# A change to a kernel

A Trainium2 kernel in Tile for eight cores. Each change is traced through the code before it is run; then its result is given, and at the end why.

## The inputs

From the reference program:

~~~python
D_MODEL = 2048
BATCH = 1
SEQ = 256
DEPTH = 1
DIFF_HEADS = 8
DIFF_QK_DIM = 64
DIFF_V_DIM = 2 * DIFF_QK_DIM
DIFF_DIM = DIFF_HEADS * DIFF_V_DIM
Q_BLOCK = 128
RWKV_HEADS = 16
RWKV_HEAD_DIM = 64
RWKV_DIM = RWKV_HEADS * RWKV_HEAD_DIM
DECAY_LORA = 64
AAA_LORA = 64
GATE_LORA = 160
RWKV_IN = 3 * RWKV_DIM + 2 * DECAY_LORA + 2 * AAA_LORA + GATE_LORA
N_MEM = 256
MEM_HEADS = 4
MEM_HEAD_DIM = 256
MEM_DIM = MEM_HEADS * MEM_HEAD_DIM
N_BRANCH = 3
BRANCH_DIM = 1024
D_FF = 5632
CONV_WIDTH = 3
N_IN = 3 * DIFF_DIM + RWKV_IN + MEM_DIM + N_BRANCH * D_MODEL
NORM_EPS = 1e-6
LNX_EPS = 64e-5
kernel_name = "hybrid_diffattn_rwkv7_memxattn_convglu_encoder"
_first_inputs = setup_float32
_narrow_inputs = setup_float32
~~~

The reference program's inputs, by name, type and shape, before any split over the cores:

~~~text
x: bfloat16 [1, 256, 2048]
mem: bfloat16 [1, 256, 2048]
attn_norm_g: bfloat16 [1, 2048]
w_in: bfloat16 [1, 2048, 13728]
diff_qk_g: bfloat16 [1, 2, 2, 64]
diff_lambda: bfloat16 [1, 4, 64]
diff_subln_g: bfloat16 [1, 128]
rwkv_mu: bfloat16 [1, 2, 3488]
rwkv_w0: bfloat16 [1, 2, 1024]
rwkv_w2: bfloat16 [1, 2, 64, 1024]
rwkv_a0: bfloat16 [1, 2, 1024]
rwkv_a2: bfloat16 [1, 2, 64, 1024]
rwkv_g2: bfloat16 [1, 160, 1024]
rwkv_k_k: bfloat16 [1, 1024]
rwkv_k_a: bfloat16 [1, 1024]
rwkv_r_k: bfloat16 [1, 16, 64]
rwkv_lnx_g: bfloat16 [1, 1024]
rwkv_lnx_b: bfloat16 [1, 1024]
mem_norm_g: bfloat16 [1, 2048]
w_mem_kv: bfloat16 [1, 2048, 2048]
mem_qk_g: bfloat16 [1, 2, 256]
w_branch: bfloat16 [1, 3, 1024, 2048]
w_out: bfloat16 [1, 2048, 2048]
ffn_norm_g: bfloat16 [1, 2048]
w_ffn_up: bfloat16 [1, 2048, 11264]
ffn_conv_w: bfloat16 [1, 3, 5632]
ffn_conv_b: bfloat16 [1, 5632]
w_ffn_down: bfloat16 [1, 5632, 2048]
~~~

## The kernel

This version passes the check below. Parts that the changes do not touch are left out, as marked.

~~~python
import numpy as np
import ml_dtypes
from concourse import mybir, bass
BF = mybir.dt.bfloat16
F32 = mybir.dt.float32
AF = mybir.ActivationFunctionType
OP = mybir.AluOpType
AX = mybir.AxisListType
ALL8 = ("core_a", "core_b", "hbm")
GROUPS = [list(range(8))]
DECAY = float(np.exp(-0.5))
def input_shard_spec():
    return {
        "rwkv_w0": (None, None, ALL8),
        "rwkv_w2": (None, None, None, ALL8),
        "rwkv_a0": (None, None, ALL8),
        "rwkv_a2": (None, None, None, ALL8),
        "rwkv_g2": (None, None, ALL8),
        "rwkv_k_k": (None, ALL8),
        "rwkv_k_a": (None, ALL8),
        "rwkv_r_k": (None, ALL8, None),
        "rwkv_lnx_g": (None, ALL8),
# ... lines 23 to 29 left out
def _consts():
    p = np.arange(128)
    cols = {}
# ... lines 33 to 51 left out
    cols["ma16"] = cols["ma"] * np.tile(b16, (1, 2))
# ... lines 53 to 55 left out
    cols["scan"] = np.tile(np.concatenate([(tt % 64 != 0), (tt % 64 != 63)])[None], (128, 1)).astype(float)
# ... lines 57 to 62 left out
def kernel(tc, ins, outs):
# ... lines 64 to 76 left out
    ENG = mybir.EngineType
    es = contextlib.ExitStack()
    with es:
        wp = es.enter_context(tc.sbuf_pool(name="wp", bufs=1))
        kp = es.enter_context(tc.sbuf_pool(name="kp", bufs=1))
        pp = es.enter_context(tc.psum_pool(name="pp", bufs=1))
        def w4(shape, name, dt=BF):
            return wp.tile(shape, dt, tag="w4", bufs=11, name=name)
        def w8(shape, name, dt=BF):
            return wp.tile(shape, dt, tag="w8", bufs=9, name=name)
        def T(shape, name, dt=BF):
            return kp.tile(shape, dt, name=name)
        def E1(shape, name, dt=BF):
            return kp.tile(shape, dt, tag="e1", bufs=7, name=name)
        def E2(shape, name, dt=BF):
            return kp.tile(shape, dt, tag="e2", bufs=6, name=name)
        def scr(shape, name, dt=F32, bufs=4):
            return kp.tile(shape, dt, tag="scr", bufs=bufs, name=name)
        def t8(nm):
            return kp.tile([128, 8, 64], BF, tag="t1", bufs=17, name=nm)
        def ps(tag, shape, name, dt=F32):
            return pp.tile(shape, dt, tag=tag, bufs={"pj": 2, "at": 2, "rw": 4}[tag], name=name)
        def lora_off(pid):
            o = pid * 64 - ((pid + 2) // 8) * 32 - ((pid + 1) // 8) * 64
            return o.with_bounds(min_val=0, max_val=352)
        hist = []
        def wdma(o, i, after=None):
            ins_ = nc.sync.dma_start(out=o, in_=i)
            if after is not None:
                tc.add_manual_dep(
# ... lines 107 to 111 left out
            if len(hist) >= 3:
                tc.add_manual_dep(
# ... lines 114 to 119 left out
        def wsplit(o, i, n=2):
            k = o.shape[1]
            st = k // n
            for q in range(n):
                wdma(o[:, q * st : (q + 1) * st], i[:, q * st : (q + 1) * st])
        V, S, G, TE = nc.vector, nc.scalar, nc.gpsimd, nc.tensor
# ... lines 126 to 128 left out
        def C(n, lo=0, hi=None):
            o, w = coff[n]
            return cb[:, o + lo : o + (w if hi is None else hi)]
# ... lines 132 to 155 left out
        def prow(name, grp, srcs, eng=None):
            t_ = {"A": rA, "B": rB, "C": rC}[grp]
            pcol[name] = (grp, cnt[grp])
            for src in srcs:
                n_, w_ = src.shape
                (eng or G).dma_start(out=t_[cnt[grp] : cnt[grp] + n_, 0:w_], in_=src)
                cnt[grp] += n_
        wl = w4([128, 16, 64], "w_lora")
        wdma(wl[:], win[:, :, bass.ds(lora_off(pid_s) + 6144, 64)])
        wr = {}
        def wload(nm, src, w=128):
            wr[nm] = (w4 if w == 128 else w8)([128, 16, w], "w_" + nm)
            wsplit(wr[nm], src)
        def wcol(c0):
            return win[:, :, bass.ds(pid_s * 128 + c0, 128)]
# ... lines 171 to 191 left out
        def wgload(n):
            wg[n] = w8([128, 16, 256], f"wg{n}")
            wsplit(wg[n], win[:, :, bass.ds(pid_s * 256 + 7584 + 2048 * n, 256)])
# ... lines 195 to 203 left out
        def PCV(a_, i):
            o_ = (2 + 5 * a_ + i if i < 5 else 17 + a_) if a_ < 3 else 20 + i
            return pfC[:, o_ : o_ + 1]
# ... lines 207 to 235 left out
        G.memset(mhalf[:], -0.5)
        def newton(ss, n, scale, eps, nm, tok=None):
            v = T([128, n], nm + "_v", F32)
            y_ = T([128, n], nm + "_y", F32)
            if tok is None:
                V.tensor_scalar(v[:], ss, scale, eps, op0=OP.mult, op1=OP.add if eps > 1e-20 else OP.max)
            else:
                V.scalar_tensor_tensor(v[:], ss, scale, tok[0], op0=OP.mult, op1=OP.mult)
                G.tensor_scalar(v[:], v[:], eps, None, op0=OP.add)
            G.tensor_tensor(y_[:], v[:], mhalf[:, 0:n], op=OP.pow)
            if tok is not None:
                G.tensor_tensor(y_[:], y_[:], tok[1], op=OP.mult)
            return y_
        def rowsum(po_, sq, nh):
            o_, _ = coff["bones"]
            r_ = C("ones", 0, 1) if nh == 1 else cb[:, o_ : o_ + 128 : 64]
            TE.matmul(po_, sq, r_, start=True, stop=True)
        def bcast(po_, col):
            TE.matmul(po_, col.broadcast_to([128, 128]), identf[:], start=True, stop=True)
        def bcast_heads(po_, cols, nm):
            ex = T([128, 4, 64], nm + "_ex", F32)
            V.tensor_copy(ex[:], cols.unsqueeze(2).broadcast_to([128, 4, 64]))
            for i in range(2):
                TE.matmul(
                    po_[:, 128 * i : 128 * i + 128], ex[:, 2 * i : 2 * i + 2, :].rearrange("p a b -> p (a b)"),
                    identf[:], start=True, stop=True,
                )
        def bc2(ap):
            return ap.unsqueeze(1).broadcast_to([128, 2, 256])
        def proj(po, w, c0, n, act_t):
            for kt in range(16):
                TE.matmul(po, w[:, kt, c0 : c0 + n], act_t[:, kt, :], start=kt == 0, stop=kt == 15)
        def send(cc, sem, dst, src, pat="R p f -> S p R f"):
            inc = cc.remote_dma_broadcast_einops(dst, src, remote_sem=sem, repeat=pat)
            cc.wait_inc(sem, inc, acquire=[dst])
# ... lines 271 to 274 left out
        for b_ in pbuf:
            V.memset(b_[:, 0:1], 0.0)
            V.memset(b_[:, 257:258], 0.0)
        prg = ps("at", [128, 16], "prg", BF)
        TE.transpose(prg[:], rg[:], cb[0:16, 0:16])
        ga_f = T([128, 16], "ga_f", F32)
# ... lines 281 to 310 left out
        def xraw_part(kg):
            act(xraw[:, 4 * kg : 4 * kg + 4, :], xpt[kg][:, :, bass.ds(half_a * 128, 128)], AF.Copy)
        for kg in range(2):
            xraw_part(kg)
        po = ps("pj", [128, 256], "po_l")
        proj(po[0:64, :], wl, 0, 64, xg)
        prA = ps("at", [128, 16], "prA", BF)
        TE.transpose(prA[:], rA[:], cb[0:16, 0:16])
        pbc = ps("at", [128, 256], "x_pbc")
# ... lines 320 to 326 left out
        def PF(n, i=0, w=1):
            grp, o = pcol[n]
            return {"A": pfA, "B": pfB, "C": pfC}[grp][:, o + i : o + i + w]
# ... lines 330 to 333 left out
        def mixa(po, n, c0_, bi):
            pb = pbuf[bi]
            V.tensor_tensor(pb[0:n, 1:257], po, rb_x[0:n, :], op=OP.mult)
            t_ = scr([128, 256], "mixt")
            act(t_[0:n], pb[0:n, 1:257], AF.Copy, scale=c0_)
            return pb, t_
        def mixb(dst, pbt, n, m0_, m1_):
            pb, t_ = pbt
            V.scalar_tensor_tensor(t_[0:n], pb[0:n, 0:256], m0_, t_[0:n], op0=OP.mult, op1=OP.add)
            V.scalar_tensor_tensor(dst, pb[0:n, 2:258], m1_, t_[0:n], op0=OP.mult, op1=OP.add)
        def mix(dst, po, n, m0_, m1_, c0_, bi):
            mixb(dst, mixa(po, n, c0_, bi), n, m0_, m1_)
# ... lines 346 to 367 left out
        def lam1():
            lpr = T([128, 2, 64], "lpr", F32)
            l4 = lamt[:].rearrange("p (a b c) -> p a b c", a=2, b=2)
            V.tensor_tensor(lpr[:], l4[:, :, 0, :], l4[:, :, 1, :], op=OP.mult)
            V.reduce_sum(lsum[:], lpr[:], axis=AX.X)
        def lam2():
            act(lsum[:], lsum[:], AF.Exp)
        def lam3():
            V.tensor_tensor(nlam[:], lsum[:, 1:2], lsum[:, 0:1], op=OP.subtract)
            V.tensor_scalar(nlam[:], nlam[:], -0.2, None, op0=OP.add)
            V.tensor_scalar(C("dist"), C("dist"), slope[:], None, op0=OP.mult)
        def lo4(dst, raw, g_, hi):
            lt = kp.tile([128, 4, 128], F32, tag="lt", bufs=1, name="lt")
            G.tensor_tensor(lt[:], raw, g_.unsqueeze(2).broadcast_to([128, 4, 128]), op=OP.mult)
            G.tensor_tensor(dst, lt[:], hi, op=OP.subtract)
        def xqs():
            for kg in range(4):
                s4 = slice(4 * kg, 4 * kg + 4)
                lo4(xql[:, s4, :], xraw[:, s4, :], ga_b[:, s4], xq[:, s4, :])
        pok = ps("pj", [128, 256], "po_k")
        proj(pok[:], wr["k"], 0, 128, xg)
        mk_ = mixa(pok[:], 128, muc[:, 2:3], 1)
# ... lines 390 to 395 left out
        act(ksq[:], kkr[:], AF.Square)
        por = ps("pj", [128, 256], "po_r")
        proj(por[:], wr["r"], 0, 128, xg)
        mr_ = mixa(por[:], 128, muc[:, 1:2], 0)
        pk = ps("at", [128, 2, 2], "pk")
        for i in range(2):
            rowsum(pk[:, i, :], ksq[:, 128 * i : 128 * i + 128], 2)
        pov = ps("pj", [128, 256], "po_v")
        def vproj(h_):
            for kt in range(8 * h_, 8 * h_ + 8):
                TE.matmul(pov[:], wr["v"][:, kt, :], xg[:, kt, :], start=kt == 0, stop=kt == 15)
        vproj(0)
        rT = T([128, 256], "t_r")
        mixb(rT[:], mr_, 128, pfA[:, 1:2], pfA[:, 5:6])
        H, L = [], []
        tok = {}
        st_ = {"pj": 0, "t": 32.5}
        LAT = {0: 0.0, 1: 1.0, 2: 1.7, 3: 2.8, 6: 5.0, 8: 5.0}
        AVAIL = {"w_dq": 33.0, "w_dk": 37.0, "w_dv": 40.0, "w_mt": 41.6, "w_mq": 44.8, "wg0": 48.0, "w_mk": 51.2, "w_mv": 54.4, "wg2": 57.6, "wg1": 60.8}
        def ready(pre):
            return all((tok.get(p, 1e9) if p not in AVAIL else AVAIL[p]) <= st_["t"] for p in pre)
        def HP(f, pre=(), opens=False, done=None, grp=None, dur=1.05):
            H.append((f, pre, opens, done, grp, dur))
        def LC(*steps):
            L.append([list(steps), 0.0])
        def F(n=1, dt=1.1):
            st_["t"] += dt
            t0 = st_["t"]
            for _ in range(n):
                held = set()
                for i, (f, pre, opens, done, grp, dur) in enumerate(H):
                    if grp not in held and ready(pre) and not (opens and st_["pj"] >= 2):
                        H.pop(i)
                        st_["pj"] += 1 if opens else 0
                        f()
                        st_["t"] += dur
                        if done:
                            tok[done] = st_["t"]
                        break
                    if grp is not None:
                        held.add(grp)
                ran = 0
                for c in L:
                    if ran < 2 and not st_.get("noL") and c[0] and c[1] <= st_["t"] and ready(c[0][0][1]):
                        f, pre, done, wait = c[0].pop(0)
                        f()
                        c[1] = st_["t"] + LAT[wait]
                        if done:
                            tok[done] = c[1]
                        ran += 1
            st_["t"] = max(st_["t"], t0 + 0.7)
        def left():
            return bool(H) or any(c[0] for c in L)
        def mm_pieces(name, shape, mms, step, pre=(), dur=1.05, pres=None):
            for a in range(0, len(mms), step):
                def run(a=a):
                    if a == 0:
                        st_[name] = ps("pj", shape, name)
                    for i in range(a, min(a + step, len(mms))):
                        o_, l_, r_, st, sp = mms[i]
                        TE.matmul(o_(st_[name]), l_, r_, start=st, stop=sp)
                HP(run, pre + ((pres(a),) if pres else ()), a == 0, name if a + step >= len(mms) else None, name, dur)
        def closes(f):
            def g():
                f()
                st_["pj"] -= 1
            return g
        mg_ = w4([128, 16, 128], "mg")
        lo = w4([128, 16, 128], "lo")
        raw = w4([128, 16, 128], "raw")
        mss = T([128, 4], "mss", F32)
        def mtr(kg):
            pt = ps("at", [128, 8, 128], "mpt", BF)
            for j in range(8):
                kt = 8 * kg + j
                TE.transpose(pt[:, j, :], mt[:, 128 * kt : 128 * kt + 128], ident)
            act(raw[:, 8 * kg : 8 * kg + 8, :], pt[:], AF.Copy)
        def mhi(kg):
            s4 = slice(4 * kg, 4 * kg + 4)
            V.tensor_tensor(
                mg_[:, s4, :], raw[:, s4, :], gm_b[:, s4].unsqueeze(2).broadcast_to([128, 4, 128]), op=OP.mult
            )
            if kg < 2:
                lo4(lo[:, s4, :], raw[:, s4, :], gm_b[:, s4], mg_[:, s4, :])
        def mlo(kg):
            for kt in range(2 * kg + 8, 2 * kg + 10):
                V.scalar_tensor_tensor(
                    lo[:, kt, :], raw[:, kt, :], PF("gm", kt), mg_[:, kt, :], op0=OP.mult, op1=OP.subtract
                )
        wb, wo_l = {}, []
        def late_loads():
            wgload(2)
            wgload(1)
            for n in (0, 2, 1):
                wb[n] = w4([128, 8, 256], f"wb{n}")
                wdma(wb[n][:], ins["w_branch"][0, n].rearrange("(k p) n -> p k n", p=128))
            wo_l.append(w8([128, 16, 256], "wo"))
            wsplit(wo_l[0], ins["w_out"][0].rearrange("(k p) n -> p k n", p=128))
            wdma(xres[:], x0[:, bass.ds(pid_s * 256, 256)].rearrange("(t p) d -> p t d", p=128))
        og, mgt, kv, box = [], [], [], {}
        def open1():
            kv.append(w8([128, 8, 2, 128], "kng", F32))
            kv.append(w4([128, 8, 256], "vg"))
            og[:] = [w4([128, 8, 256], f"og{n}") for n in range(3)]
            box["col1"] = tc.collective(
                replica_groups=GROUPS, shared_outs=[og[0][:], og[1][:], og[2][:], kv[0][:], kv[1][:]], sems=5
            )
            box["c1"] = box["col1"].__enter__()
        def msq(q):
            sq = scr([128, 512], "msq", BF)
            act(sq[:], mt[:, 512 * q : 512 * q + 512], AF.Square, accum_out=mss[:, q : q + 1])
        def k0():
            ms2 = T([128, 1], "ms2", F32)
            V.reduce_sum(ms2[:], mss[:], axis=AX.X)
            st_["rs_m"] = newton(ms2[:], 1, 1.0 / 2048, 1e-6, "rsm")
            r2 = T([128, 1], "rsm2", F32)
            G.tensor_tensor(r2[:], st_["rs_m"][:], st_["rs_m"][:], op=OP.mult)
            st_["rsm2"] = r2
        LC(*[(lambda q=q: msq(q), ("w_mt",), None, 1) for q in range(4)], (k0, (), "k0", 2))
        LC(*[(lambda kg=kg: mhi(kg), (f"mtr{kg // 2}", "prb"), f"mhi{kg}", 1) for kg in range(4)], *[(lambda kg=kg: mlo(kg), (), "mlo" if kg == 3 else None, 1) for kg in range(4)])
        mm_pieces("pqk", [128, 2, 256], [
            ((lambda po, a_=a_: po[:, a_, :]), wr[nm][:, kt, :], xg[:, kt, :], kt == 0, kt == 15)
            for a_, nm in enumerate(("dq", "dk")) for kt in range(16)], 8, pres=lambda a: ("w_dq", "w_dk")[a // 16])
        LC((lambda: late_loads(), ("mhi3",), None, 1))
        dqf = T([128, 3, 256], "dqf", F32)
        dqz, dkn = dqf[:, 0:2, :], dqf[:, 2, :]
        G.memset(dqz, 0.0)
        def d1():
            pqk = st_["pqk"]
            dsq = scr([128, 2, 256], "dsq", BF)
            act(dsq[:], pqk[:], AF.Square)
            for m in range(2):
                s = slice(64 * m, 64 * m + 64)
                act(dqz[s, m, :], pqk[s, 0, :], AF.Copy, scale=gq8[s])
            st_["dsq"] = dsq
        gq8 = T([128, 1], "gq8", F32)
        sub8 = T([128, 1], "sub8", F32)
        LC((lam1, (), None, 2), (lam2, (), None, 2), (lam3, (), "lam", 1))
        mqf = T([128, 4], "mqf", F32)
        gfh = T([128, 2], "gfh", F32)
        def d2():
            pss = ps("at", [128, 4, 2], "pss")
            for a_ in range(2):
                for i in range(2):
                    rowsum(pss[:, 2 * a_ + i, :], st_["dsq"][:, a_, 128 * i : 128 * i + 128], 2)
            tk = T([128, 2, 8], "dtok", F32)
            for i, src in enumerate((rsx2, rs_x)):
                V.tensor_copy(
                    tk[:, i, :].rearrange("p (a i m) -> p a i m", a=2, i=2),
                    src[:].unsqueeze(1).unsqueeze(3).broadcast_to([128, 2, 2, 2]),
                )
            st_["drs"] = newton(pss[:].rearrange("p a b -> p (a b)"), 8, 1.0 / 64, 1e-6, "drs", (tk[:, 0, :], tk[:, 1, :]))
        def d3():
            pdk = ps("at", [128, 256], "pdk")
            bcast_heads(pdk, st_["drs"][:, 4:8], "drs")
            tk_ = scr([128, 256], "dktmp")
            act(tk_[:], st_["pqk"][:, 1, :], AF.Copy, scale=PF("dqk", 1))
            V.tensor_tensor(dkn, tk_[:], pdk[:], op=OP.mult)
        LC((d1, ("pqk", "prb"), None, 1), (d2, (), None, 3), (closes(d3), (), "dqk", 2))
        for kg in range(2):
            HP(lambda kg=kg: mtr(kg), ("w_mt",), done=f"mtr{kg}", dur=0.6)
        mm_pieces("pvv", [128, 2, 128], [
            ((lambda po, i=i: po[:, i, :]), xg[:, kt, 128 * i : 128 * i + 128], wr["dv"][:, kt, :], kt == 0, kt == 15)
            for i in range(2) for kt in range(16)], 16, ("w_dv",))
        dv = T([128, 2, 128], "dv")
        def dv1():
            for i in range(2):
                act(dv[:, i, :], st_["pvv"][:, i, :], AF.Copy, scale=rs_x[:, i : i + 1])
        LC((closes(dv1), ("pvv",), "dv", 1))
        mm_pieces("pmq", [128, 2, 128], [
            ((lambda po, fh=fh: po[:, fh, :]), wr["mq"][:, kt, 128 * fh : 128 * fh + 128], (xq, xql)[q][:, kt, :],
             q == 0 and kt == 0, q == 1 and kt == 15)
            for fh in range(2) for q in range(2) for kt in range(16)], 16, ("xq", "w_mq"))
        mqn = T([128, 2, 128], "mqn", F32)
        def q1():
            sq = scr([128, 2, 128], "mqsq", BF)
            act(sq[:], st_["pmq"][:], AF.Square)
            for fh in range(2):
                act(mqn[:, fh, :], st_["pmq"][:, fh, :], AF.Copy, scale=mqf[:, fh : fh + 1])
            st_["mqsq"] = sq
        def q2():
            pmr = ps("at", [128, 1], "pmr2")
            for fh in range(2):
                TE.matmul(pmr[:], st_["mqsq"][:, fh, :], C("ones", 0, 1), start=fh == 0, stop=fh == 1)
            st_["mrq"] = newton(pmr[:], 1, 1.0 / 256, 1e-6, "mrq", (rsq_x[:, 1:2], rsq_x[:, 0:1]))
        LC((closes(q1), ("pmq",), None, 1), (q2, (), "mq", 3))
        tgt = T([128, 3, 2, 256], "tgt")
        def gate_e(n, j):
            z_ = scr([128, 256], "zg")
            V.tensor_tensor(z_[:], st_[f"pg{n}{j}"][:], rb_x[:], op=OP.mult)
            act(tgt[:, n, j, :], z_[:], AF.Tanh, scale=0.5)
        def gates(n):
            for j in range(2):
                for a in range(2):
                    def run(n=n, j=j, a=a):
                        if a == 0:
                            st_[f"pg{n}{j}"] = ps("pj", [128, 256], "pgate")
                        for kt in range(8 * a, 8 * a + 8):
                            TE.matmul(st_[f"pg{n}{j}"][:], wg[n][:, kt, 128 * j : 128 * j + 128], xg[:, kt, :], start=kt == 0, stop=kt == 15)
                    HP(run, (f"wg{n}",), a == 0, f"pg{n}{j}" if a else None, f"pg{n}{j}")
                LC((closes(lambda n=n, j=j: gate_e(n, j)), (f"pg{n}{j}",), f"tg{n}{j}", 1))
        mm_pieces("pmk", [128, 2, 128], [
            ((lambda po, fh=fh: po[:, fh, :]), wr["mk"][:, kt, 128 * fh : 128 * fh + 128], (mg_, lo)[q][:, kt, :],
             q == 0 and kt == 0, q == 1 and kt == 15)
            for fh in range(2) for q in range(2) for kt in range(16)], 16, ("mhi3", "w_mk"), pres=lambda a: "mlo" if a // 16 % 2 else "mhi3")
        def k1():
            sq = scr([128, 2, 128], "mksq", BF)
            act(sq[:], st_["pmk"][:], AF.Square)
            tk_ = scr([128, 2, 128], "mktmp")
            for fh in range(2):
                act(tk_[:, fh, :], st_["pmk"][:, fh, :], AF.Copy, scale=mqf[:, 2 + fh : 3 + fh])
            st_["mksq"], st_["mkt"] = sq, tk_
        def k2():
            pmr = ps("at", [128, 1], "pmr")
            for fh in range(2):
                TE.matmul(pmr[:], st_["mksq"][:, fh, :], C("ones", 0, 1), start=fh == 0, stop=fh == 1)
            st_["mrk"] = newton(pmr[:], 1, 1.0 / 256, 1e-6, "mrk", (st_["rsm2"][:], st_["rs_m"][:]))
        knl = T([128, 2, 128], "knl", F32)
        def k3():
            pmb = ps("at", [128, 128], "pmb")
            bcast(pmb[:], st_["mrk"][:])
            V.tensor_tensor(knl[:], st_["mkt"][:], pmb[:].unsqueeze(1).broadcast_to([128, 2, 128]), op=OP.mult)
            send(box["c1"], box["c1"].sems[3], kv[0][:].rearrange("p r a t -> p r (a t)"), knl[:].rearrange("p a t -> p (a t)"))
        LC((closes(k1), ("pmk", "k0"), None, 1), (k2, (), None, 3), (k3, ("open1",), "mk", 6))
        mm_pieces("pmv", [128, 256], [
            ((lambda po: po[:]), mg_[:, kt, :], wr["mv"][:, kt, :], kt == 0, kt == 15) for kt in range(16)], 8, ("mhi3", "w_mv"))
        mvl = T([128, 256], "mvl")
        def mv1():
            act(mvl[:], st_["pmv"][:], AF.Copy, scale=st_["rs_m"][:])
            send(box["c1"], box["c1"].sems[4], kv[1][:], mvl[:])
        LC((closes(mv1), ("pmv", "k0", "open1"), "mv", 6))
        LC((lambda: open1(), ("mhi3",), "open1", 0))
        aT = E1([128, 2, 256], "aT")
        def da1(qt):
            p_ = ps("at", [128, 2, 256], "pss2")
            for m in range(2):
                TE.matmul(p_[:, m, :], dqz[:, m, 128 * qt : 128 * qt + 128], dkn, start=True, stop=True)
            st_[f"pss2{qt}"] = p_
        def da2(qt):
            sb = scr([128, 2, 256], "dsb")
            drs = st_["drs"]
            for m in range(2):
                V.scalar_tensor_tensor(
                    sb[:, m, :], st_[f"pss2{qt}"][:, m, :], drs[:, 2 * qt + m : 2 * qt + m + 1], sd[:, qt, :], op0=OP.mult, op1=OP.add
                )
            mx = T([128, 6], f"dmx{qt}", F32)
            V.reduce_max(mx[:, 0:2], sb[:], axis=AX.X)
            V.tensor_scalar(mx[:, 0:2], mx[:, 0:2], -1.0, None, op0=OP.mult)
            e_ = scr([128, 2, 256], "de")
            for m in range(2):
                act(e_[:, m, :], sb[:, m, :], AF.Exp, bias=mx[:, m : m + 1], accum_out=mx[:, 2 + m : 3 + m])
            st_[f"de{qt}"], st_[f"dmx{qt}"] = e_, mx
        def da3(qt):
            e_, mx = st_[f"de{qt}"], st_[f"dmx{qt}"]
            V.reciprocal(mx[:, 4:6], mx[:, 2:4])
            V.tensor_tensor(mx[:, 5:6], mx[:, 5:6], nlam[:], op=OP.mult)
            V.tensor_scalar(e_[:, 0, :], e_[:, 0, :], mx[:, 4:5], None, op0=OP.mult)
            at_ = kp.tile([128, 256], BF, tag="ap", bufs=2, name=f"at_{qt}")
            V.scalar_tensor_tensor(at_[:], e_[:, 1, :], mx[:, 5:6], e_[:, 0, :], op0=OP.mult, op1=OP.add)
            st_[f"at{qt}"] = at_
        def da4(qt):
            pT = ps("at", [128, 2, 128], "paT", BF)
            for kt in range(2):
                TE.transpose(pT[:, kt, :], st_[f"at{qt}"][:, 128 * kt : 128 * kt + 128], ident)
            act(aT[:, :, 128 * qt : 128 * qt + 128], pT[:], AF.Copy)
        def da5():
            pod = ps("at", [128, 256], "pod")
            for kt in range(2):
                TE.matmul(pod[:], dv[:, kt, :], aT[:, kt, :], start=kt == 0, stop=kt == 1)
            osq = scr([128, 256], "osq", BF)
            act(osq[:], pod[:], AF.Square)
            od = scr([128, 256], "od")
            act(od[:], pod[:], AF.Copy, scale=sub8[:])
            st_["od"], st_["osq"] = od, osq
        def da6():
            pos = ps("at", [128, 2], "pos")
            for i in range(2):
                rowsum(pos[:, i : i + 1], st_["osq"][:, 128 * i : 128 * i + 128], 1)
            st_["orr"] = newton(pos[:], 2, 1.0 / 128, 1e-6, "orr")
        o_df = T([128, 256], "o_df")
        def da7():
            ors = ps("at", [128, 256], "ors")
            for i in range(2):
                bcast(ors[:, 128 * i : 128 * i + 128], st_["orr"][:, i : i + 1])
            V.tensor_tensor(o_df[:], st_["od"][:], ors[:], op=OP.mult)
            send(box["c1"], box["c1"].sems[0], og[0][:], o_df[:])
        for qt in range(2):
            LC(*[(lambda f=f, qt=qt: f(qt), ("dqk", "lam"), t_, w) for f, w, t_ in ((da1, 1, None), (da2, 3, None), (da3, 2, None), (da4, 1, f"aT{qt}"))])
        LC((da5, ("dv", "aT0", "aT1"), None, 1), (da6, (), None, 3), (da7, ("open1",), "og0", 8))
        pair_t = (pid_t // 2) * 2
        def ma1():
            p_ = ps("at", [128, 256], "pms2")
            for fh in range(2):
                TE.matmul(
                    p_[:].rearrange("p (a b) -> p a b", a=2), mqn[:, fh, :], kv[0][:, bass.ds(pair_t, 2), fh, :],
                    start=fh == 0, stop=fh == 1,
                )
            mx = T([128, 3], "mmx", F32)
            V.reduce_max(mx[:, 0:1], p_[:], axis=AX.X)
            V.tensor_scalar(mx[:, 0:1], mx[:, 0:1], st_["mrq"][:], -1.0, op0=OP.mult, op1=OP.mult)
            e_ = scr([128, 256], "me")
            act(e_[:], p_[:], AF.Exp, scale=st_["mrq"][:], bias=mx[:, 0:1], accum_out=mx[:, 1:2])
            st_["me"], st_["mmx"] = e_, mx
        def ma2():
            mx = st_["mmx"]
            V.reciprocal(mx[:, 2:3], mx[:, 1:2])
            pr_ = kp.tile([128, 256], BF, tag="ap", bufs=2, name="mpr")
            V.tensor_scalar(pr_[:], st_["me"][:], mx[:, 2:3], None, op0=OP.mult)
            st_["mpr"] = pr_
        pair_a = (pid_a // 2) * 2
        mv = T([128, 2, 256], "mv")
        def ma3():
            act(mv[:], kv[1][:, bass.ds(pair_a, 2), :], AF.Copy)
            pT = ps("at", [128, 2, 128], "pmT", BF)
            for kt in range(2):
                TE.transpose(pT[:, kt, :], st_["mpr"][:, 128 * kt : 128 * kt + 128], ident)
            mT = T([128, 2, 128], "mT")
            act(mT[:], pT[:], AF.Copy)
            st_["mT"] = mT
        def ma4():
            pom = ps("at", [128, 2, 128], "pom")
            for fh in range(2):
                for kt in range(2):
                    TE.matmul(pom[:, fh, :], mv[:, kt, 128 * fh : 128 * fh + 128], st_["mT"][:, kt, :], start=kt == 0, stop=kt == 1)
            o_mm = T([128, 256], "o_mm")
            act(o_mm[:], pom[:].rearrange("p a b -> p (a b)"), AF.Copy)
            send(box["c1"], box["c1"].sems[2], og[2][:], o_mm[:])
        LC((ma1, ("mk", "mq"), None, 3), (ma2, (), None, 2), (ma3, ("mv",), None, 1), (ma4, (), "og2", 8))
        gates(0)
        gates(2)
        def gate1_mm(th, j):
            sl = slice(128 * th, 128 * th + 128)
            if j == 0:
                st_[f"pg1{th}"] = ps("pj", [128, 2, 128], "pgate1")
            for kt in range(16):
                TE.matmul(st_[f"pg1{th}"][:, j, :], wg[1][:, kt, 128 * j : 128 * j + 128], xg[:, kt, sl], start=kt == 0, stop=kt == 15)
        def gate1_e(th):
            sl = slice(128 * th, 128 * th + 128)
            z_ = scr([128, 2, 128], "zg1")
            V.tensor_tensor(z_[:], st_[f"pg1{th}"][:], rb_x[:, sl].unsqueeze(1).broadcast_to([128, 2, 128]), op=OP.mult)
            act(tgt[:, 1, :, sl], z_[:], AF.Tanh, scale=0.5)
        for j in range(2):
            HP(lambda j=j: gate1_mm(0, j), ("wg1",), j == 0, "pg10" if j else None, "pg10")
        LC((closes(lambda: gate1_e(0)), ("pg10",), "tg10", 1))
        msum = E2([128, 2, 256], "msum", F32)
        def branch(n, th, first):
            sl = slice(128 * th, 128 * th + 128)
            pb2 = ps("pj", [128, 2, 128], "pbr")
            for j in range(2):
                for k_ in range(8):
# ... lines 746 to 752 left out
            else:
                t_ = scr([128, 2, 128], "gt")
                V.scalar_tensor_tensor(t_[:], tgt[:, n, :, sl], 1.0, pb2[:], op0=OP.add, op1=OP.mult)
                V.tensor_tensor(msum[:, :, sl], msum[:, :, sl], t_[:], op=OP.add)
        for n in (0, 2):
            HP(lambda n=n: branch(n, 0, n == 0), (f"og{n}", f"tg{n}0", f"tg{n}1"), grp="br")
        def prb():
            prB = ps("at", [128, 32], "prB", BF)
            TE.transpose(prB[:, 0:nB], rB[0:nB, :], cb[0:nB, 0:nB])
            V.tensor_copy(pfB[:, 0:nB], prB[:, 0:nB])
            V.tensor_copy(gm_b[:], PF("gm", 0, 16))
            V.tensor_scalar(gq8[:], PF("dqk"), 0.125, None, op0=OP.mult)
            V.tensor_scalar(sub8[:], PF("sub"), 0.8, None, op0=OP.mult)
            V.tensor_scalar(mqf[:, 0:2], PF("mqk", 0, 2), 1.0 / 16, None, op0=OP.mult)
            V.tensor_copy(mqf[:, 2:4], PF("mqk", 2, 2))
        def prc():
            prC = ps("at", [128, 32], "prC", BF)
            TE.transpose(prC[:], rC[:], cb[0:32, 0:32])
            V.tensor_copy(pfC[:], prC[:])
            V.tensor_scalar(gfh[:], PF("gf", 0, 2), 0.5, None, op0=OP.mult)
# ... lines 773 to 781 left out
        pz = ps("at", [128, 2, 256], "pz")
        for d in range(2):
            TE.matmul(pz[:, d, :], wls[:, d, :], tw[:, d, :], start=True, stop=True)
        pa = ps("at", [128, 2, 256], "pa")
# ... lines 786 to 813 left out
        def fl2(t):
            return t[:].rearrange("p a b -> p (a b)")
        BE, KA = t8("BE"), t8("KA")
        V.tensor_tensor(fl2(BE), fl2(ta), fl2(iP), op=OP.mult)
        AR = E2([128, 8, 2, 64], "AR")
# ... lines 819 to 835 left out
        def smm(dst, lf, rf, extra=None, plist=range(8)):
            for p in plist:
                for h in range(2):
                    s = slice(64 * h, 64 * h + 64)
                    TE.matmul(dst(p)[s], lf(p)[s], rf(p)[s], start=True, stop=extra is None)
                    if extra is not None:
                        lf2, rf2 = extra
                        TE.matmul(dst(p)[s], lf2(p)[s], rf2(p)[s], start=False, stop=True)
        def tr64(dst, src, plist=range(8)):
            for p in plist:
                for h in range(2):
                    s = slice(64 * h, 64 * h + 64)
                    TE.transpose(dst(p)[s], src(p)[s], cb[s, coff["ident"][0] + 64 * h : coff["ident"][0] + 64 * h + 64])
        def b8(n):
            return C(n).unsqueeze(1).broadcast_to([128, 8, 64])
        mg = C("mg")
        ma = C("ma")
        NM = E2([128, 8, 128], "NM")
        KM = E2([128, 8, 128], "KM")
        def gram_mm(L_, d):
            pg = ps("rw", [128, 4, 128], "pg")
            smm(lambda p: pg[:, p - 4 * d, :], lambda p: L_[:, p, :],
                lambda p: AR[:, p, :, :].rearrange("q a b -> q (a b)"), plist=range(4 * d, 4 * d + 4))
            return pg
        def gram_ev(dst, d, pg):
            V.tensor_tensor(
                dst[:, 4 * d : 4 * d + 4, :], pg[:],
                mg[:, 128 * d : 128 * d + 128].unsqueeze(1).broadcast_to([128, 4, 128]), op=OP.mult,
            )
        An = t8("An")
        N0, A0, L1, L1T, L2T = t8("N0"), t8("A0"), t8("L1"), t8("L1T"), t8("L2T")
        X, TX = t8("X0"), t8("TX0")
        def msk(n, d):
            return C(n)[:, 64 * d : 64 * d + 64].unsqueeze(1).broadcast_to([128, 4, 64])
# ... lines 870 to 877 left out
        N_ = NM[:, :, 0:64]
        def early1():
            for d in range(2):
                V.tensor_tensor(An[:, 4 * d : 4 * d + 4, :], pA[:, 4 * d : 4 * d + 4, :], msk("ma", d), op=OP.mult)
            V.tensor_tensor(TX[:], b8("i64"), A0[:], op=OP.subtract)
            V.tensor_tensor(X[:], b8("i64"), N0[:], op=OP.subtract)
        def early2():
            for d in range(2):
                gram_ev(NM, d, pgs[d])
        def kam():
            V.tensor_tensor(kdir[:], kdir[:], bc2(kT[:]), op=OP.mult)
            V.tensor_tensor(fl2(KA), fl2(kdir), fl2(iP), op=OP.mult)
            G.tensor_copy(PC[:, 0:4], Piv[:, 0, :, 63])
            G.tensor_copy(PC[:, 4:8], Piv[:, 1, :, 0])
        PC = T([128, 8], "PC", F32)
        Piv = Pi[:].rearrange("q d (n t) -> q d n t", t=64)
        def sq_mm(nc_, ac_):
            pn = ps("rw", [128, 8, 64], "pn")
            smm(lambda p: pn[:, p, :], lambda p: ac_[:, p, :], lambda p: nc_[:, p, :])
            pa_ = ps("rw", [128, 8, 64], "pa_")
            smm(lambda p: pa_[:, p, :], lambda p: nc_[:, p, :], lambda p: ac_[:, p, :])
            return pn, pa_
        def sq_ev(pn, pa_, lv):
            N2, A2 = t8(f"N2_{lv}"), t8(f"A2_{lv}")
            act(N2[:], pn[:], AF.Copy)
            act(A2[:], pa_[:], AF.Copy)
            return N2, A2
# ... lines 905 to 914 left out
        def toks1():
            pt1 = ps("rw", [128, 2, 8, 64], "pt1", BF)
            tr64(lambda p: pt1[:, 0, p, :], lambda p: AR[:, p, 0, :])
            tr64(lambda p: pt1[:, 1, p, :], lambda p: BE[:, p, :])
            act(tokA[:, :, 0, :], pt1[:, 0], AF.Copy)
            act(tokB[:], pt1[:, 1], AF.Copy)
        def toks2():
            pt2 = ps("rw", [128, 12, 64], "pt2", BF)
            tr64(lambda p: pt2[:, p, :], lambda p: KA[:, p, :])
            tr64(lambda p: pt2[:, 8 + p, :], lambda p: vT[:, 64 * p : 64 * p + 64], plist=range(4))
            act(tokV[:], pt2[:, 8:12, :], AF.Copy)
            act(tg[:], gl[:, 4:7, :], AF.Tanh, scale=0.5)
            act(tokK[:], pt2[:, 0:8, :], AF.Copy)
        def toks3():
            pmv = ps("rw", [128, 8, 64], "pmv")
            smm(lambda p: pmv[:, p, :], lambda p: KM[:, p, 0:64], lambda p: tokV[:, p % 4, :])
            act(tokA[:, :, 1, :], pmv[:], AF.Copy)
        def gramk():
            pgs = [gram_mm(KA, d) for d in range(2)]
            for d in range(2):
                gram_ev(KM, d, pgs[d])
        def masks():
            V.tensor_tensor(L1T[:], An[:], b8("b32"), op=OP.mult)
            V.tensor_tensor(L1[:], N_, b8("b32"), op=OP.mult)
            V.tensor_tensor(L2T[:], An[:], b8("b64"), op=OP.mult)
        for lv in range(3):
# ... lines 941 to 951 left out
            X, TX = Xn, TXn
# ... lines 953 to 959 left out
        py = ps("rw", [128, 8, 64], "py")
# ... lines 961 to 975 left out
        X, TX = Xn, TXn
# ... lines 977 to 986 left out
        R = t8("R")
        V.tensor_tensor(R[:], X[:], pz3[:], op=OP.subtract)
        F(2)
        QR = E2([128, 8, 2, 64], "QR")
# ... lines 991 to 1001 left out
        XM = t8("XM")
# ... lines 1003 to 1008 left out
        ST = t8("ST")
# ... lines 1010 to 1013 left out
        RT_ = t8("RT_")
        def hop(st):
            pst = ps("rw", [128, 2, 64], "pst")
            for d, (p, nx) in enumerate(((st + 1, st + 2), (6 - st, 5 - st))):
                smm(lambda p_: pst[:, d, :], lambda p_: XM[:, p, :], lambda p_: ST[:, p, :], plist=(p,))
                V.scalar_tensor_tensor(
                    ST[:, nx, :], pst[:, d, :], PC[:, p : p + 1], Psi[:, p, :], op0=OP.mult, op1=OP.add
                )
        pY = ps("rw", [128, 4, 64], "pY")
        for h in range(2):
            s = slice(64 * h, 64 * h + 64)
            TE.matmul(pY[s].rearrange("p a b -> p (a b)"), zer[s], kkn[s], start=True, stop=False)
        st_["noL"] = True
        hop(0)
        V.tensor_tensor(RT_[:], prt[:], AR[:, :, 1, :], op=OP.add)
        for n in range(4):
            for h in range(2):
                s = slice(64 * h, 64 * h + 64)
                for d in range(2):
                    p = 4 * d + n
                    TE.matmul(pY[s, n, :], QR[s, p, 1, :], NM[s, p, 64:128], start=False, stop=False)
                    TE.matmul(pY[s, n, :], tokV[s, n, :], KM[s, p, 64:128], start=False, stop=False)
        def yadd(p, stop):
            for h in range(2):
                s = slice(64 * h, 64 * h + 64)
                TE.matmul(pY[s, p % 4, :], ST[s, p, :], RT_[s, p, :], start=False, stop=stop)
        F(1)
        hop(1)
        for p in (1, 6, 2, 5):
            yadd(p, False)
        F(2)
        yadd(3, False)
        yadd(4, True)
        yb = T([128, 256], "yb")
        V.tensor_copy(yb[:], pY[:].rearrange("p a b -> p (a b)"))
        rkp = scr([128, 256], "rkp", BF)
        V.scalar_tensor_tensor(rkp[:], rT[:], PF("rk"), kT[:], op0=OP.mult, op1=OP.mult)
        pm = ps("rw", [128, 256], "pm")
        TE.matmul(pm[:], C("cent"), yb[:], start=True, stop=True)
        ysq = scr([128, 256], "ysq", BF)
        act(ysq[:], pm[:], AF.Square)
        pb_ = ps("rw", [128, 256], "pb_")
        TE.matmul(pb_[:], C("bones"), rkp[:], start=True, stop=True)
        pv = ps("rw", [128, 2, 2], "pv")
        for i in range(2):
# ... lines 1059 to 1070 left out
        yrs = ps("rw", [128, 256], "yrs")
        bcast_heads(yrs, yr[:], "yr")
        bon = E1([128, 256], "bon", F32)
        V.tensor_tensor(bon[:], pb_[:], vT[:], op=OP.mult)
        V.tensor_scalar(bon[:], bon[:], PF("lb"), None, op0=OP.add)
        V.tensor_tensor(yc[:], yc[:], yrs[:], op=OP.mult)
        V.tensor_tensor(yc[:], yc[:], bon[:], op=OP.add)
        o_rw = T([128, 256], "o_rw")
        V.tensor_tensor(o_rw[:], yc[:], gg[:], op=OP.mult)
        send(box["c1"], box["c1"].sems[1], og[1][:], o_rw[:])
        st_["noL"] = False
        while left():
            F(1, 0.1)
        c1, col1 = box["c1"], box["col1"]
        col1.__exit__(None, None, None)
        h2g = w8([128, 2, 8, 2, 128], "h2g")
        sg = T([128, 8, 2], "sg", F32)
        mgt[:] = [w4([128, 8, 2, 128], f"mgt{i}") for i in range(2)]
        col2 = tc.collective(
            replica_groups=GROUPS, shared_outs=[mgt[0][:], mgt[1][:], h2g[:, 0], h2g[:, 1], sg[:]], sems=5
# ... lines 1091 to 1093 left out
        for th in range(2):
            sl = slice(128 * th, 128 * th + 128)
            if th == 1:
                for j in range(2):
                    gate1_mm(1, j)
                gate1_e(1)
                branch(0, 1, True)
                branch(2, 1, False)
            pb2 = ps("pj", [128, 2, 128], "pbr1")
            for j in range(2):
                for k_ in range(8):
                    TE.matmul(pb2[:, j, :], wb[1][:, k_, 128 * j : 128 * j + 128], og[1][:, k_, sl], start=k_ == 0, stop=k_ == 7)
            t_ = scr([128, 2, 128], "gt1")
            V.scalar_tensor_tensor(t_[:], tgt[:, 1, :, sl], 1.0, pb2[:], op0=OP.add, op1=OP.mult)
            V.tensor_tensor(mbh[:, th], msum[:, :, sl], t_[:], op=OP.add)
            send(c2, c2.sems[3 + th], mgt[th][:].rearrange("p r a t -> p r (a t)"), mbh[:, th].rearrange("p a t -> p (a t)"))
        FT = [(0, 128), (128, 128), (256, 128), (384, 128), (512, 128), (640, 64)]
# ... lines 1111 to 1123 left out
            pw = ps("at", [128, 2, 128], "pwo")
# ... lines 1125 to 1148 left out
        def up_mm(i, th=None):
            f0, n_ = FT[i]
            if i not in pus:
                pus[i] = ps(("pj", "at")[i % 2], [128, 2, 256], "pu")
            pu = pus[i]
            for a_ in range(2 if i < 5 else 1):
                for kt in range(16):
                    l_ = wu[kt // 3][:, kt % 3, a_, f0 : f0 + 128] if i < 5 else wrem[:, kt].rearrange("p a f -> p (a f)")
                    if th is None:
                        TE.matmul(pu[:, a_, :], l_, h2g[:, :, kt // 2, kt % 2, :], start=kt == 0, stop=kt == 15)
                    else:
                        TE.matmul(pu[:, a_, 128 * th : 128 * th + 128], l_, h2g[:, th, kt // 2, kt % 2, :], start=kt == 0, stop=kt == 15)
        def ssq():
            for th in range(2):
                for j in range(2):
                    TE.matmul(pssq[:, th : th + 1], x2s[:, j, 128 * th : 128 * th + 128], C("ones", 0, 1), start=j == 0, stop=j == 1)
            V.tensor_copy(scol[:], pssq[:])
            send(c2, c2.sems[2], sg[:], scol[:])
            col2.__exit__(None, None, None)
# ... lines 1168 to 1177 left out
        def rb2_make():
            s2t = T([128, 2], "s2t", F32)
            V.reduce_sum(s2t[:], sg[:].rearrange("p r t -> p t r"), axis=AX.X)
            rs2 = newton(s2t[:], 2, 1.0 / 2048, 1e-6, "rs2")
            pr2 = ps("rw", [128, 256], "pr2")
            for i in range(2):
                bcast(pr2[:, 128 * i : 128 * i + 128], rs2[:, i : i + 1])
            V.tensor_copy(rb2[:], pr2[:])
        def up_ev(i):
# ... lines 1187 to 1199 left out
            ac = kp.tile([128, 256], BF, tag="ac", bufs=3, name=f"ac{i}")
# ... lines 1201 to 1209 left out
        pd = [ps("rw", [128, 256], f"pd{i}") for i in range(2)]
        def down(i, t_):
            n_ = FT[i][1]
            for r_ in range(8):
                TE.matmul(pd[t_][:], ag[i][0:n_, r_, 128 * t_ : 128 * t_ + 128], wd[i][0:n_, r_, :], start=False, stop=i == 5 and r_ == 7)
        for t_ in range(2):
# ... lines 1216 to 1222 left out
        for t_ in range(2):
# ... lines 1224 to 1234 left out
~~~

## The check

Each version is built for the chip and then run in the instruction-level simulator with its race detector on. The run must end, and the outputs must be finite and agree with the reference within bounds. A version can fail by a data race, a semaphore race, a deadlock, NaN or inf, wrong values, a read of memory that it has not written, or a refusal by the build. The simulator fills memory that was never written with NaN and refuses most reads of bytes that still belong to an earlier tile. Tile gives a tile its slot at its first write; tiles of one tag take their slots in the order in which the code first writes them, while other ready work may be reordered; a deadlock over slots is found when the kernel is built.

## Change 1, to the kernel above

~~~diff
--- before.py
+++ after.py
@@ -253,8 +253,12 @@
         def bcast(po_, col):
             TE.matmul(po_, col.broadcast_to([128, 128]), identf[:], start=True, stop=True)
         def bcast_heads(po_, cols, nm):
+            heads_mm(po_, heads_ex(cols, nm))
+        def heads_ex(cols, nm):
             ex = T([128, 4, 64], nm + "_ex", F32)
             V.tensor_copy(ex[:], cols.unsqueeze(2).broadcast_to([128, 4, 64]))
+            return ex
+        def heads_mm(po_, ex):
             for i in range(2):
                 TE.matmul(
                     po_[:, 128 * i : 128 * i + 128], ex[:, 2 * i : 2 * i + 2, :].rearrange("p a b -> p (a b)"),
@@ -409,7 +413,7 @@
         mixb(rT[:], mr_, 128, pfA[:, 1:2], pfA[:, 5:6])
         H, L = [], []
         tok = {}
-        st_ = {"pj": 0, "t": 32.5}
+        st_ = {"pj": 0, "at": 0, "t": 32.5}
         LAT = {0: 0.0, 1: 1.0, 2: 1.7, 3: 2.8, 6: 5.0, 8: 5.0}
         AVAIL = {"w_dq": 33.0, "w_dk": 37.0, "w_dv": 40.0, "w_mt": 41.6, "w_mq": 44.8, "wg0": 48.0, "w_mk": 51.2, "w_mv": 54.4, "wg2": 57.6, "wg1": 60.8}
         def ready(pre):
@@ -436,7 +440,9 @@
                         held.add(grp)
                 ran = 0
                 for c in L:
-                    if ran < 2 and not st_.get("noL") and c[0] and c[1] <= st_["t"] and ready(c[0][0][1]):
+                    if c[0] and getattr(c[0][0][0], "hold", False) and st_["at"]:
+                        continue
+                    if ran < 2 and c[0] and c[1] <= st_["t"] and ready(c[0][0][1]):
                         f, pre, done, wait = c[0].pop(0)
                         f()
                         c[1] = st_["t"] + LAT[wait]
@@ -455,6 +461,17 @@
                         o_, l_, r_, st, sp = mms[i]
                         TE.matmul(o_(st_[name]), l_, r_, start=st, stop=sp)
                 HP(run, pre + ((pres(a),) if pres else ()), a == 0, name if a + step >= len(mms) else None, name, dur)
+        def holds(f):
+            def g():
+                f()
+                st_["at"] = 1
+            g.hold = True
+            return g
+        def frees(f):
+            def g():
+                f()
+                st_["at"] = 0
+            return g
         def closes(f):
             def g():
                 f()
@@ -545,13 +562,18 @@
                     src[:].unsqueeze(1).unsqueeze(3).broadcast_to([128, 2, 2, 2]),
                 )
             st_["drs"] = newton(pss[:].rearrange("p a b -> p (a b)"), 8, 1.0 / 64, 1e-6, "drs", (tk[:, 0, :], tk[:, 1, :]))
-        def d3():
-            pdk = ps("at", [128, 256], "pdk")
-            bcast_heads(pdk, st_["drs"][:, 4:8], "drs")
+        def d3a():
+            st_["dex"] = heads_ex(st_["drs"][:, 4:8], "drs")
             tk_ = scr([128, 256], "dktmp")
             act(tk_[:], st_["pqk"][:, 1, :], AF.Copy, scale=PF("dqk", 1))
-            V.tensor_tensor(dkn, tk_[:], pdk[:], op=OP.mult)
-        LC((d1, ("pqk", "prb"), None, 1), (d2, (), None, 3), (closes(d3), (), "dqk", 2))
+            st_["dkt"] = tk_
+        def d3b():
+            pdk = ps("at", [128, 256], "pdk")
+            heads_mm(pdk, st_["dex"])
+            st_["pdk"] = pdk
+        def d3():
+            V.tensor_tensor(dkn, st_["dkt"][:], st_["pdk"][:], op=OP.mult)
+        LC((d1, ("pqk", "prb"), None, 1), (d2, (), None, 3), (closes(d3a), (), None, 1), (holds(d3b), (), None, 1), (frees(d3), (), "dqk", 1))
         for kg in range(2):
             HP(lambda kg=kg: mtr(kg), ("w_mt",), done=f"mtr{kg}", dur=0.6)
         mm_pieces("pvv", [128, 2, 128], [
@@ -614,9 +636,12 @@
         def k3():
             pmb = ps("at", [128, 128], "pmb")
             bcast(pmb[:], st_["mrk"][:])
+            st_["pmb"] = pmb
+        def k4():
+            pmb = st_["pmb"]
             V.tensor_tensor(knl[:], st_["mkt"][:], pmb[:].unsqueeze(1).broadcast_to([128, 2, 128]), op=OP.mult)
             send(box["c1"], box["c1"].sems[3], kv[0][:].rearrange("p r a t -> p r (a t)"), knl[:].rearrange("p a t -> p (a t)"))
-        LC((closes(k1), ("pmk", "k0"), None, 1), (k2, (), None, 3), (k3, ("open1",), "mk", 6))
+        LC((closes(k1), ("pmk", "k0"), None, 1), (k2, (), None, 3), (holds(k3), (), None, 1), (frees(k4), ("open1",), "mk", 6))
         mm_pieces("pmv", [128, 256], [
             ((lambda po: po[:]), mg_[:, kt, :], wr["mv"][:, kt, :], kt == 0, kt == 15) for kt in range(16)], 8, ("mhi3", "w_mv"))
         mvl = T([128, 256], "mvl")
@@ -677,11 +702,16 @@
             ors = ps("at", [128, 256], "ors")
             for i in range(2):
                 bcast(ors[:, 128 * i : 128 * i + 128], st_["orr"][:, i : i + 1])
+            st_["ors"] = ors
+        def da8():
+            ors = st_["ors"]
             V.tensor_tensor(o_df[:], st_["od"][:], ors[:], op=OP.mult)
             send(box["c1"], box["c1"].sems[0], og[0][:], o_df[:])
         for qt in range(2):
-            LC(*[(lambda f=f, qt=qt: f(qt), ("dqk", "lam"), t_, w) for f, w, t_ in ((da1, 1, None), (da2, 3, None), (da3, 2, None), (da4, 1, f"aT{qt}"))])
-        LC((da5, ("dv", "aT0", "aT1"), None, 1), (da6, (), None, 3), (da7, ("open1",), "og0", 8))
+            def w_(f, wrap=lambda g: g, qt=qt):
+                return wrap(lambda: f(qt))
+            LC((w_(da1, holds), ("dqk", "lam"), None, 1), (w_(da2, frees), (), None, 3), (w_(da3), (), None, 2), (w_(da4), (), f"aT{qt}", 1))
+        LC((da5, ("dv", "aT0", "aT1"), None, 1), (da6, (), None, 3), (holds(da7), (), None, 1), (frees(da8), ("open1",), "og0", 8))
         pair_t = (pid_t // 2) * 2
         def ma1():
             p_ = ps("at", [128, 256], "pms2")
@@ -690,6 +720,9 @@
                     p_[:].rearrange("p (a b) -> p a b", a=2), mqn[:, fh, :], kv[0][:, bass.ds(pair_t, 2), fh, :],
                     start=fh == 0, stop=fh == 1,
                 )
+            st_["pms2"] = p_
+        def ma1b():
+            p_ = st_["pms2"]
             mx = T([128, 3], "mmx", F32)
             V.reduce_max(mx[:, 0:1], p_[:], axis=AX.X)
             V.tensor_scalar(mx[:, 0:1], mx[:, 0:1], st_["mrq"][:], -1.0, op0=OP.mult, op1=OP.mult)
@@ -720,7 +753,7 @@
             o_mm = T([128, 256], "o_mm")
             act(o_mm[:], pom[:].rearrange("p a b -> p (a b)"), AF.Copy)
             send(box["c1"], box["c1"].sems[2], og[2][:], o_mm[:])
-        LC((ma1, ("mk", "mq"), None, 3), (ma2, (), None, 2), (ma3, ("mv",), None, 1), (ma4, (), "og2", 8))
+        LC((holds(ma1), ("mk", "mq"), None, 1), (frees(ma1b), (), None, 3), (ma2, (), None, 2), (ma3, ("mv",), None, 1), (ma4, (), "og2", 8))
         gates(0)
         gates(2)
         def gate1_mm(th, j):
@@ -1023,7 +1056,6 @@
         for h in range(2):
             s = slice(64 * h, 64 * h + 64)
             TE.matmul(pY[s].rearrange("p a b -> p (a b)"), zer[s], kkn[s], start=True, stop=False)
-        st_["noL"] = True
         hop(0)
         V.tensor_tensor(RT_[:], prt[:], AR[:, :, 1, :], op=OP.add)
         for n in range(4):
@@ -1078,7 +1110,6 @@
         o_rw = T([128, 256], "o_rw")
         V.tensor_tensor(o_rw[:], yc[:], gg[:], op=OP.mult)
         send(box["c1"], box["c1"].sems[1], og[1][:], o_rw[:])
-        st_["noL"] = False
         while left():
             F(1, 0.1)
         c1, col1 = box["c1"], box["col1"]
~~~

### Trace

1. The hunks in order.
 (a) `bcast_heads` is split into `heads_ex` (VectorE copy into SBUF `nm+"_ex"`) and `heads_mm` (two matmuls).
 (b) `st_` gains the key `"at": 0`.
 (c) `F` skips a chain whose next step has `hold` while `st_["at"]` is set; the `noL` test goes.
 (d) `holds` and `frees` set and clear the flag.
 (e) `d3` becomes `d3a`, `d3b`, `d3`; `pdk` (tag `at`, 2 slots) and `dktmp` (tag `scr`, 4 slots) now live across steps.
 (f) `k3` splits into `k3`/`k4`, and `open1` moves to `k4`.
 (g) `da1`/`da2` get the wrappers; `da7` splits into `da7`/`da8`, and `open1` moves to `da8`.
 (h) `ma1` splits into `ma1`/`ma1b`.
 (i) Both `noL` assignments go, so chains run between the hops.

2. Hunk (a). `bcast_heads(po_, cols, nm)` evaluates `heads_ex` first, then `heads_mm`, so the remaining callers, for `pkb` and `yrs`, keep copy-then-matmul. `ex` is [128,4,64] F32; the slice `ex[:, 2*i:2*i+2, :]` gives 128 columns, and `po_` columns 0..127 and 128..255 are filled. In `d3b` the tile `pdk` itself goes in and is sliced there. Both matmuls have `start=True` on disjoint columns of one bank. The Trainium skill's PSUM page says such a flag clears bits and not data, and nothing accumulates here afterwards, so the first 128 columns survive.

3. New names. `st_["dex"]` and `st_["dkt"]` are written in `d3a`, `st_["pdk"]` in `d3b`, and all are read in the following steps of the same chain. `st_["pmb"]`, `st_["ors"]` and `st_["pms2"]` likewise go from one step to the next. Does `"at"` collide with `f"at{qt}"`? Those keys are `at0` and `at1`. The `mm_pieces` names (`pqk`, `pmq`, `pmk`, `pvv`, `pmv`) differ from the new ones too.

4. Closures. `w_` binds `qt=qt` as a default, so `lambda: f(qt)` keeps 0 or 1 for its chain. `holds(g)` returns a function with `g.hold = True`; `frees` and `closes` return functions without it, so `getattr(..., False)` yields False. In the `LC` lists every step is still (f, pre, done, wait). Waits 1, 3, 2, 6 and 8 are keys of `LAT`.

5. `closes(d3a)` lowers `pj` before `dkn` is made. Does anything still read `pqk` after that? `d1` reads it for `dsq` and `dqz`, and `d3a` for `dktmp`; `d3` reads only `st_["dkt"]` and `st_["pdk"]`. So the last read of the `pj` slot is emitted before the count falls.

6. Can the trace loop spin for ever in `while left()`? The flag is set by `d3b`, `k3`, `da1`, `da7` and `ma1`. The freeing steps `d3`, `da2` and `ma1b` have an empty `pre`; `k4` and `da8` need only `open1`. `open1` needs `mhi3`, whose chain needs `mtr0`, `mtr1` and `prb`; none of these steps shown carries `hold`. The call site of `prb` is among lines left out, but `d1` also requires `prb`, and every holder except `k3` and `ma1` sits behind `d1`. `k3` follows `pmk`, which needs `mhi3`, and `ma1` needs `mk`. Every held flag therefore has a reachable release.

7. Two holders at once? A trip of `F` with `da1(0)` ready runs it and sets the flag; later in the same trip `da1(1)` meets the `continue`. Next trip `da2(0)` clears the flag, and the chain for `qt=1` may then start. The blocked chain does not use up `ran`. At most one `at` tile is held across steps by this rule.

8. Slots of `at`. One is held, leaving one for `pss`, `mpt`, `pmr`, `paT`, `pod`, `pos`, `pmT` and `pom`. Each of these is written and read inside its own step, so it can be released without a later `at` tile. The main line takes `pz` and `pa` with no test of the flag. If `pmb` were held then, `pa` would wait for either `pz` or `pmb`. `pmb` is released by `V.tensor_tensor(knl[:], ...)`, which needs `mkt` and nothing of `pa`; `pss2` is released by `da2`, which needs `drs` and `sd`. Waiting is possible, but no cycle through the held tile appears. The readers of `pz` lie in omitted lines.

9. Slots of `scr`. Does a longer life make a cycle with `at`? `mktmp` now lives to `k4`, `od` to `da8`, `dktmp` from `d3a` to `d3`. `da2` needs `dsb` while `pss2` is held. The other tiles that can be live, such as `mqsq` or `mksq`, are read by `q2` and `k2`, whose `at` tiles fit the second slot. A cycle over `scr` would need four live tiles whose readers all sit behind a fifth. `od` and `osq` start only after both `de` tiles end, since `da5` needs `aT0` and `aT1`; `me` starts only after `mk`, when `mktmp` is finished. `mqsq` belongs to weights due at 44.8, `mksq` to 51.2, so these pairs tend to spread out. The exact interleaving cannot be fixed without the omitted `F` calls. This remains a small risk, not a finding.

10. Tag `ap` has two slots for `at_0`, `at_1` and `mpr`. Each is read one step after its write, by a transpose in `da4` or `ma3`. `mpr` comes after `mk` and `mv`; a third tile waits for the transpose of an earlier one, which needs no `ap` slot.

11. Removal of `noL`. Chains now emit inside the `F(1)` and `F(2)` calls while `pY` accumulates. Could one clear the has-written bits of `pY`? `pY` is tag `rw`; the chain steps use `at` and `pj`, and two live tiles never share a bank. `ST`, `RT_`, `PC` and `Psi` are not touched by any chain step shown. `rkp` and `ysq` take `scr` in the main line and are read by `rw` matmuls.

12. `branch` may now be emitted earlier, because `og0` can be set between hops. It writes `msum` (tag `E2`, 6 slots) and takes `pj`, gated by `grp="br"`. The printed `E2` tiles `AR`, `NM`, `KM` and `QR` are all created before the hops, so none of those queues behind `msum` there. The body of `branch` is partly left out.

13. Sends. `k4` sends on `sems[3]`, `da8` on `sems[0]`, `ma4` on `sems[2]`, `o_rw` on `sems[1]`: still one semaphore per send. `box["c1"]` exists, because `open1` now guards the step holding the `send`, and `ma4` follows `mk`. Tokens `mk` and `og0` are set by the sending step, so `ma1` and `branch` are still emitted after `wait_inc(..., acquire=[dst])`. All eight cores run the same order, so no core's send waits on a peer's later one.

14. Weighing. No changed read lacks its writer, no bank is shared by two open groups in one quadrant, and the trace loop ends. The riskiest new access is the `at` tile held across steps, above all `pmb` and `ors` waiting for `open1`. It is closed by the `continue` on `hold`, which leaves one slot free, and by releasing reads that need no later `at` tile. What remains is a slot cycle over `scr` and `at` in an interleaving that cannot be seen. The forecast is that the version passes.

Verdict before the run: it passes the check (chance of passing: 82 in 100).

### Result

The version passed the check.

## Why change 1 passed

A near version deadlocked:

~~~text
concourse.bass_interp.DeadlockException: Deadlock detected!
Tile prC_1316 (needed by I-1317, InstMatmult from kernel.py::788) is waiting for a slot of tag 'at' of pool 'pp' (bufs=2); all of that tag's slots are held by pss2_1294, pss2_1297.
If the tiles on a line above must be live at the same time, raise bufs= for their tag or give some of them another tag.
Core 0, ins I-1318, InstTensorCopy from kernel.py::789 deadlocked waiting for instruction I-1317, InstMatmult from kernel.py::788 to complete in instruction I-1318
Core 0, ins I-1319, InstTensorScalarPtr from kernel.py::790 deadlocked waiting for instruction I-1318, InstTensorCopy from kernel.py::789 to complete in instruction I-1319
[cut]
~~~

From that version to this one (the hunks that bear on the fault; 3 others are left out):

~~~diff
--- before.py
+++ after.py
@@ -414,5 +414,5 @@
         H, L = [], []
         tok = {}
-        st_ = {"pj": 0, "t": 32.5}
+        st_ = {"pj": 0, "at": 0, "t": 32.5}
         LAT = {0: 0.0, 1: 1.0, 2: 1.7, 3: 2.8, 6: 5.0, 8: 5.0}
         AVAIL = {"w_dq": 33.0, "w_dk": 37.0, "w_dv": 40.0, "w_mt": 41.6, "w_mq": 44.8, "wg0": 48.0, "w_mk": 51.2, "w_mv": 54.4, "wg2": 57.6, "wg1": 60.8}
@@ -441,5 +441,7 @@
                 ran = 0
                 for c in L:
-                    if ran < 2 and not st_.get("noL") and c[0] and c[1] <= st_["t"] and ready(c[0][0][1]):
+                    if c[0] and getattr(c[0][0][0], "hold", False) and st_["at"]:
+                        continue
+                    if ran < 2 and c[0] and c[1] <= st_["t"] and ready(c[0][0][1]):
                         f, pre, done, wait = c[0].pop(0)
                         f()
@@ -460,4 +462,15 @@
                         TE.matmul(o_(st_[name]), l_, r_, start=st, stop=sp)
                 HP(run, pre + ((pres(a),) if pres else ()), a == 0, name if a + step >= len(mms) else None, name, dur)
+        def holds(f):
+            def g():
+                f()
+                st_["at"] = 1
+            g.hold = True
+            return g
+        def frees(f):
+            def g():
+                f()
+                st_["at"] = 0
+            return g
         def closes(f):
             def g():
@@ -696,6 +709,8 @@
             send(box["c1"], box["c1"].sems[0], og[0][:], o_df[:])
         for qt in range(2):
-            LC(*[(lambda f=f, qt=qt: f(qt), ("dqk", "lam"), t_, w) for f, w, t_ in ((da1, 1, None), (da2, 3, None), (da3, 2, None), (da4, 1, f"aT{qt}"))])
-        LC((da5, ("dv", "aT0", "aT1"), None, 1), (da6, (), None, 3), (da7, (), None, 1), (da8, ("open1",), "og0", 8))
+            def w_(f, wrap=lambda g: g, qt=qt):
+                return wrap(lambda: f(qt))
+            LC((w_(da1, holds), ("dqk", "lam"), None, 1), (w_(da2, frees), (), None, 3), (w_(da3), (), None, 2), (w_(da4), (), f"aT{qt}", 1))
+        LC((da5, ("dv", "aT0", "aT1"), None, 1), (da6, (), None, 3), (holds(da7), (), None, 1), (frees(da8), ("open1",), "og0", 8))
         pair_t = (pid_t // 2) * 2
         def ma1():
~~~

The easiest place to break is tag `at`, which `ps` gives two slots. `da1` and `da2`, already separate steps in the kernel above, leave `pss2` live between them, and one trip of `F` may run two chains (`ran < 2`).

The near version had no hold. `da1` for `qt=0` and `qt=1` could both be emitted before either `da2`. Its message shows this: "all of that tag's slots are held by pss2_1294, pss2_1297", while `prC_1316` waits for a slot. `prC` is the tile of `prc`, a transpose that `V.tensor_copy(pfC[:], prC[:])` reads. The `da2` reads that would free a slot likely stand behind that copy in VectorE's order; the message is cut before it says so.

In this version `w_(da1, holds)` sets `st_["at"] = 1`, and while that flag is set `continue` skips any chain whose next step has `hold`. The second `da1` is therefore emitted only after `w_(da2, frees)`. One `at` tile at most is carried between chain steps, and the other slot serves `prC`, whose reader follows in the same function.

The slot count comes from the code, and Tile's first-write order is the stated rule. The `noL` test dropped in the same hunk is not what frees a slot: without it chains can only run in more places. Three hunks are left out, so whether the near version still set `noL` is not shown.

On a chip. No chip run of this version is shown, and a pass in the simulator leaves that open.

The trace in hindsight. Step 7 decided it: `da1(1)` meets the `continue`, so one `at` tile at most is held across steps. Step 8 lists the users of the free slot without `prC`, the very tile the near version starved. Step 14 puts `pmb` and `ors` first, whereas the near version's message shows the two `pss2` tiles. Step 8 also argues release from data needs alone (`da2` needs `drs` and `sd`); those needs were the same in the near version, which deadlocked, so that argument does not by itself rule out a cycle.

Step 10 is false where it says that "`mpr` comes after `mk` and `mv`": `ma2` writes `mpr` once `ma1` has had `mk` and `mq`, and `mv` guards only its reader, `ma3`.

Step 13 is too wide: "`open1` now guards the step holding the `send`" holds for `k4`, `da8` and `mv1` only. The `o_rw` send on `sems[1]`, which the step lists, stands in the main line with no token test; it relies on `open1` having run by then. The pass shows that it had.

The pass also settles the `scr` doubt of step 9, which rested on left-out `F` calls, and the `branch` doubt of step 12, for the simulator.

To carry over. When a step that writes and reads a PSUM tile is split so that the tile lives between scheduled steps, count how many such tiles can be live at once against `bufs`, and look for the line that leaves a slot for users emitted in between.
